# Transformer block: sliding-window and differential attention, then top-4 mixture of experts

A Trainium2 kernel in raw Bass, and a series of changes to it. Each change is traced through the code, then its result is given.

The kernel runs two halves one after the other, each with hand-written streams for the engines that are ordered against each other by semaphores. The attention half normalises `x`, projects it in five column chunks, and walks 64 units of two attention kinds, with TensorE doing scores, turns of the probabilities and products, and ScalarE and VectorE evacuating PSUM. The expert half adds the output projection into `x2`, computes router logits, builds a list of (expert, rows) items, and adds the gated `b2` product into `x2` before storing it to `acc_d`. A loop over the items gathers rows, applies the two expert matmuls and scatters with an add into `acc_d`, after which a final norm writes the output. TensorE's `b2_product` and VectorE's `add_b2` exchange two PSUM banks through `b2_done` and `acc_ready`.

## The inputs

The reference program's inputs, by name, type and shape:

~~~text
x: float32 [1, 1024, 1024]
attn_norm_g: float32 [1, 1024]
w_in: float32 [1, 1024, 4352]
b_in: float32 [1, 4352]
swa_sinks: float32 [1, 8]
diff_lambda_q1: float32 [1, 64]
diff_lambda_k1: float32 [1, 64]
diff_lambda_q2: float32 [1, 64]
diff_lambda_k2: float32 [1, 64]
diff_subln_g: float32 [1, 128]
w_swa_out: float32 [1, 512, 1024]
w_diff_out: float32 [1, 512, 1024]
w_o: float32 [1, 1024, 1024]
ffn_norm_g: float32 [1, 1024]
router_w: float32 [1, 1024, 32]
router_b: float32 [1, 32]
w1: float32 [1, 32, 1024, 2048]
b1: float32 [1, 32, 2048]
w2: float32 [1, 32, 1024, 1024]
b2: float32 [1, 32, 1024]
final_norm_g: float32 [1024]
~~~

## The kernel

This version passes the check below. Parts that the changes do not touch are left out, as marked.

~~~python
import numpy as np
from contextlib import ExitStack
import concourse.bass as bass
from concourse import mybir
F32 = mybir.dt.float32
BF16 = mybir.dt.bfloat16
I32 = mybir.dt.int32
U32 = mybir.dt.uint32
ALU = mybir.AluOpType
ACT = mybir.ActivationFunctionType
AX = mybir.AxisListType
P = 128
D = 1024
S = 1024
NT = S // P
KD = D // P
HD = 64
SWA_HEADS, SWA_KV = 8, 2
DIFF_HEADS = 4
NEXP, TOPK = 32, 4
FF = 1024
EPS = 1e-5
ATT_SCALE = HD ** -0.5
LAM_INIT = 0.8 - 0.6
NEG = -1.0e30
C_QA, C_KA, C_VA, C_QB, C_KB, C_VB, C_GA, C_GB, C_END = 0, 512, 640, 768, 1280, 1792, 2304, 3328, 4352
NCAT = C_GA
CHUNKS = [(C_QA, 512), (C_KA, 256), (C_QB, 512), (C_KB, 512), (C_VB, 512)]
TURNED_CHUNKS = 4
UNITS = [(kind, i, j) for i in range(NT) for j in range(4) for kind in ("swa", "diff")]
NU = len(UNITS)
# ... lines 32 to 43 left out
def units_before(kind, u):
    return sum(1 for x in UNITS[:u] if x[0] == kind)
def keys_of(unit):
    kind, i, _ = unit
    if kind == "diff":
        return list(range(i + 1))
    return [i - 1, i] if i else [0]
def program(nc, a):
    with ExitStack() as kept:
        tabs_s = kept.enter_context(nc.sbuf_tensor("tabs_s", [P, 3 * P], F32))
        reg_h = kept.enter_context(nc.sbuf_tensor("reg_h", [P, 8192], F32))
        reg_r = kept.enter_context(nc.sbuf_tensor("reg_r", [P, 3 * 8192], F32))
        x_back = kept.enter_context(nc.semaphore("x_back"))
        attention_half(nc, a, tabs_s, reg_h, reg_r, x_back)
        expert_half(nc, a, tabs_s, reg_h, reg_r, x_back)
def attention_half(nc, a, tabs_s, reg_h, reg_r, x_back):
# ... lines 60 to 63 left out
    with ctx:
        def sb(name, shape, dt=F32):
            return ctx.enter_context(nc.sbuf_tensor(name, shape, dt))
        def sem(name):
            return ctx.enter_context(nc.semaphore(name))
        pair = [ctx.enter_context(nc.psum_tensor(f"pair{i}", [P, 1024], F32)) for i in range(2)]
        bank = [pair[i // 2][:, 512 * (i % 2):512 * (i % 2 + 1)] for i in range(4)]
        bank += [ctx.enter_context(nc.psum_tensor(f"bank{i}", [P, 512], F32))[:, :] for i in range(4, 8)]
# ... lines 72 to 82 left out
        subln = sb("subln", [P, 2 * HD])
        early = sb("early", [P, D + NCAT + 2 * NT * HD])
        g1_b = early[:, 0:D]
        bias_b = early[:, D:D + NCAT]
        cos_s = early[:, D + NCAT:D + NCAT + NT * HD].rearrange("p (t d) -> p t d", t=NT)
        sin_s = early[:, D + NCAT + NT * HD:].rearrange("p (t d) -> p t d", t=NT)
        reg_qa = sb("reg_qa", [P, 4096])
        reg_qb = sb("reg_qb", [P, 4096])
# ... lines 91 to 118 left out
        ring = [reg_ka[:, 0:1024], reg_ka[:, 1024:2048], reg_g[:, 0:1024], reg_g[:, 1024:2048]]
        sg = [[early[:, (2 * b + c) * 512:(2 * b + c + 1) * 512] for c in range(2)] for b in range(2)]
        first_in, rope_in, late_in = sem("first_in"), sem("rope_in"), sem("late_in")
        x_in = [sem("x_in0"), sem("x_in1")]
        rms_ready = sem("rms_ready")
# ... lines 124 to 130 left out
        score_ready, max_ready, exp_ready = sem("score_ready"), sem("max_ready"), sem("exp_ready")
        mix_ready, p_turned = sem("mix_ready"), sem("p_turned")
        pT_act, pT_dve = sem("pT_act"), sem("pT_dve")
        pv_ready, o_taken = sem("pv_ready"), sem("o_taken")
        subln_rms, subln_done = sem("subln_rms"), sem("subln_done")
        o_turned, oaT_ready, obT_ready = sem("o_turned"), sem("oaT_ready"), sem("obT_ready")
        wsd_in, wo_in = sem("wsd_in"), sem("wo_in")
        gw_in = [sem(f"gw_in{i}") for i in range(4)]
        gate_ready, gate_sig, y_ready, mix_done = sem("gate_ready"), sem("gate_sig"), sem("y_ready"), sem("mix_done")
        x_d = a["x"][0].rearrange("(t p) n -> t p n", p=P)
        w_in_d = a["w_in"][0].rearrange("(k p) n -> p k n", p=P)
        N_FIRST, N_ROPE, N_LATE = 2 * 16, 2 * 16, 10 * 16
        NPROJ = len(CHUNKS) * NT
        block = ctx.enter_context(nc.Block())
        @block.sync
        def _(sp):
            sp.dma_start(xin[0], x_d[0]).then_inc(x_in[0], 16)
            sp.dma_start(g1_b, a["attn_norm_g"][0].partition_broadcast(P)).then_inc(first_in, 16)
            sp.dma_start(tabs_s[:, :], tabs_d).then_inc(first_in, 16)
            sp.dma_start(xin[1], x_d[1]).then_inc(x_in[1], 16)
            def load_chunk(c):
                at, n = CHUNKS[c]
                if c >= 2:
                    sp.wait_ge(proj_done, NT * (c - 1))
                sp.dma_start(wch[c % 2][:, 0:8 * n].rearrange("p (k n) -> p k n", k=KD),
                             w_in_d[:, :, at:at + n]).then_inc(w_in_s[c % 2], 16)
            load_chunk(0)
            for t in range(2, NT):
                sp.wait_ge(h_ready, t - 1)
                sp.dma_start(xin[t % 2], x_d[t]).then_inc(x_in[t % 2], 16)
                if t == 3:
                    sp.dma_start(early[:, D + NCAT:], rope_d).then_inc(rope_in, 16)
                    sp.dma_start(bias_b, a["b_in"][0, 0:NCAT].partition_broadcast(P)).then_inc(rope_in, 16)
            load_chunk(1)
            for n, name in enumerate(("diff_lambda_q1", "diff_lambda_k1", "diff_lambda_q2", "diff_lambda_k2")):
                sp.dma_start(lamv[:, n * HD:(n + 1) * HD], a[name][0].partition_broadcast(P)).then_inc(late_in, 16)
            sp.dma_start(subln[:, :], a["diff_subln_g"][0].partition_broadcast(P)).then_inc(late_in, 16)
            sp.dma_start(sinks, a["swa_sinks"][0].partition_broadcast(P)).then_inc(late_in, 16)
            with nc.allow_non_contiguous_dma(reason="2048 gate biases, one for a partition"):
                for n in range(4):
                    sp.dma_start(gate_bias[:, 4 * n:4 * n + 4],
                                 a["b_in"][0, C_GA + 512 * n:C_GA + 512 * (n + 1)].rearrange("(k p) -> p k", p=P)).then_inc(late_in, 16)
            for c in range(2, len(CHUNKS)):
                load_chunk(c)
            w_ga_gb = [a["w_in"][0, :, at:at + D].rearrange("(k p) n -> p k n", p=P) for at in (C_GA, C_GB)]
            sp.wait_ge(pv_ready, NU)
            def load_gate(g):
                if g >= 4:
                    d, br = (g - 4) // 2, g % 2
                    sp.wait_ge(gate_ready, 4 * d + 3 + br)
                d, br = g // 2, g % 2
                sp.dma_start(ring[g % 4].rearrange("p (k n) -> p k n", k=KD),
                             w_ga_gb[br][:, :, d * P:(d + 1) * P]).then_inc(gw_in[g % 4], 16)
            for g in range(2):
                load_gate(g)
            w_swa = a["w_swa_out"][0].rearrange("(g j d) n -> g d j n", g=2, j=4)
            sp.wait_ge(o_taken, NU)
            for g in range(2):
                sp.dma_start(w_sd[64 * g:64 * g + 64, 0, :, :], w_swa[g]).then_inc(wsd_in, 16)
            sp.dma_start(w_sd[:, 1, :, :], a["w_diff_out"][0].rearrange("(j p) n -> p j n", p=P)).then_inc(wsd_in, 16)
            for g in range(2, 4):
                load_gate(g)
            sp.dma_start(wo_s, a["w_o"][0].rearrange("(k p) n -> p k n", p=P)).then_inc(wo_in, 16)
            for g in range(4, 2 * KD):
                load_gate(g)
            sp.wait_ge(gate_ready, 4 * KD)
            sp.dma_start(x2, a["x"][0].rearrange("(t p) n -> p t n", p=P)).then_inc(x_back, 16)
        @block.scalar
        def _(act):
            def norm_rms(t):
                act.wait_ge(x_in[t % 2], 16 * (t // 2 + 1))
                act.activation(junk, xin[t % 2], ACT.Square, accum_out=ss1[:, t:t + 1])
                act.drain()
                act.activation(rms1[:, t:t + 1], ss1[:, t:t + 1], ACT.Sqrt, bias=eps_c, scale=1.0 / D).then_inc(rms_ready, 1)
            def store_h(t):
                act.wait_ge(h_turned, 2 * t + 1)
                act.activation(hT[:, 0:4, t * P:(t + 1) * P], bank[4 + 2 * (t % 2)][:, :].rearrange("p (k n) -> p k n", k=4),
                               ACT.Copy).then_inc(hT_act, 1)
            act.wait_ge(lam_dot, 1)
            def store_qk(n):
# ... lines 211 to 214 left out
                if c == 1:
                    act.activation(kaT[:, blk], b[:, 0:P], ACT.Copy).then_inc(qk_stored, 1)
                else:
                    dst = {0: qaT, 2: qbT, 3: kbT}[c]
                    act.activation(dst[:, :, blk], b[:, :].rearrange("p (j n) -> p j n", j=4), ACT.Copy).then_inc(qk_stored, 1)
# ... lines 220 to 230 left out
            def exps(u):
                kind, i, j = UNITS[u]
                n = len(keys_of(UNITS[u])) * P
                for c in range(2):
                    act.wait_ge(max_ready, 2 * u + c + 1)
                    if c == 0 and u >= 2:
                        act.wait_ge(p_turned, 2 * (u - 1))
                    s = 2 * (u % 2) + c
                    act.activation(probs[u % 2][c][:, 0:n], pair[c][:, 0:n], ACT.Exp, bias=nm[:, s:s + 1],
# ... lines 240 to 243 left out
            def store_p(u):
                kind = UNITS[u][0]
                n = len(keys_of(UNITS[u])) * P * (2 if kind == "swa" else 1)
                act.wait_ge(p_turned, 2 * u + 1)
                if u >= 2:
                    act.wait_ge(pv_ready, u - 1)
                w = min(n, 512)
                act.activation(pT[u % 2][:, 0:w], bank[4][:, 0:w], ACT.Copy).then_inc(pT_act, 1)
            act.wait_ge(late_in, N_LATE)
# ... lines 253 to 271 left out
        def _(dve):
# ... lines 273 to 281 left out
            def store_h(t):
                dve.wait_ge(h_turned, 2 * t + 2)
                dve.tensor_copy(hT[:, 4:8, t * P:(t + 1) * P],
                                bank[5 + 2 * (t % 2)][:, :].rearrange("p (k n) -> p k n", k=4)).then_inc(hT_dve, 1)
            def bias_and_rope(n):
                c, t = divmod(n, NT)
                at, w = CHUNKS[c]
                if n == 0:
                    dve.wait_ge(rope_in, N_ROPE)
                dve.wait_ge(proj_done, n + 1)
                b = bank[n % 2]
                if c == 4:
                    dve.tensor_tensor(vb[:, t, :], b[:, :], bias_b[:, at:at + w], ALU.add).then_inc(proj_taken, 1)
                    return
                w = P if c == 1 else 512
                if c == 1:
                    dve.tensor_tensor(va[:, t, :], b[:, P:2 * P], bias_b[:, at + P:at + 2 * P], ALU.add)
                x = biased[n % 2]
                dve.tensor_tensor(x[:, 0:w], b[:, 0:w], bias_b[:, at:at + w], ALU.add).then_inc(proj_taken, 1)
                dve.drain()
                heads = w // HD
# ... lines 303 to 342 left out
            def maxima(u):
                kind, i, j = UNITS[u]
                keys = keys_of(UNITS[u])
                for c in range(2):
# ... lines 347 to 355 left out
                    if kind == "swa":
                        head = j + 4 * c
                        dve.tensor_scalar(nm[:, s:s + 1], mx[:, s:s + 1], -ATT_SCALE, neg_sinks[:, head:head + 1],
                                          ALU.mult, ALU.min).then_inc(max_ready, 1)
                    elif n > masked:
                        dve.tensor_scalar(nm[:, s:s + 1], mx[:, s:s + 1], coef[:, c:c + 1], -ATT_SCALE, ALU.max, ALU.mult).then_inc(max_ready, 1)
                    else:
                        dve.tensor_scalar(nm[:, s:s + 1], mx[:, s:s + 1], -ATT_SCALE, None, ALU.mult).then_inc(max_ready, 1)
            def exp_count(u):
                return 2 * u + 2 * units_before("swa", u)
# ... lines 366 to 384 left out
            def store_p(u):
                kind, i, j = UNITS[u]
                n = len(keys_of(UNITS[u])) * P
                if kind == "swa" or n <= 512:
                    return
                dve.wait_ge(p_turned, 2 * u + 2)
                if u >= 2:
                    dve.wait_ge(pv_ready, u - 1)
# ... lines 393 to 442 left out
        def _(pe):
            pe.wait_ge(first_in, N_FIRST)
            def turn_h(t):
                pe.wait_ge(h_ready, t + 1)
                for half in range(2):
                    if t >= 2:
                        pe.wait_ge(hT_act if half == 0 else hT_dve, t - 1)
                    for k in range(4):
                        ins = pe.transpose(bank[4 + 2 * (t % 2) + half][:, k * P:(k + 1) * P],
# ... lines 452 to 467 left out
            def turn_rope(n):
# ... lines 469 to 472 left out
                if n >= 2:
                    pe.wait_ge(qk_stored, n - 1)
                for j in range(1 if c == 1 else 4):
                    ins = pe.transpose(bank[2 + n % 2][:, j * P:(j + 1) * P], roped[n % 2][:, j * P:(j + 1) * P], ident)
                ins.then_inc(rope_turned, 1)
# ... lines 478 to 487 left out
            def scores(u):
                kind, i, j = UNITS[u]
                keys = keys_of(UNITS[u])
                k0, n = keys[0] * P, len(keys) * P
                for c in range(2):
                    if u >= 1:
                        sinks_too = UNITS[u - 1][0] == "swa"
                        pe.wait_ge(exp_ready, 2 * (u - 1) + 2 * units_before("swa", u - 1) + (1 if c == 0 else 3 if sinks_too else 2))
                    q = (qaT if kind == "swa" else qbT)[64 * c:64 * c + 64, j, i * P:(i + 1) * P]
                    kk = (kaT[64 * c:64 * c + 64, :] if kind == "swa" else kbT[64 * c:64 * c + 64, j, :])
                    for h in range(0, n, 512):
                        w = min(512, n - h)
                        ins = pe.matmul(pair[c][:, h:h + w], q, kk[:, k0 + h:k0 + h + w], start=True, stop=True)
                    ins.then_inc(score_ready, 1)
            def turn_p(u):
                kind, i, j = UNITS[u]
                n = len(keys_of(UNITS[u]))
                pe.wait_ge(mix_ready, u + 1)
                if u >= 1:
                    pe.wait_ge(pT_act, u)
                    done = sum(1 for x in UNITS[:u] if x[0] == "diff" and len(keys_of(x)) > 4)
                    if done:
                        pe.wait_ge(pT_dve, done)
                tiles = [(c, m) for c in range(2) for m in range(n)] if kind == "swa" else [(0, m) for m in range(n)]
                for at, (c, m) in enumerate(tiles):
                    ins = pe.transpose(bank[4 + at // 4][:, (at % 4) * P:(at % 4 + 1) * P],
                                       probs[u % 2][c][:, m * P:(m + 1) * P], ident)
                    if at == min(3, len(tiles) - 1):
                        ins.then_inc(p_turned, 1)
                        ins = None
                if ins is None:
                    pe.drain()
                    pe.sem_inc(p_turned, 1)
                else:
                    ins.then_inc(p_turned, 1)
            def product(u):
                kind, i, j = UNITS[u]
                keys = keys_of(UNITS[u])
                pe.wait_ge(pT_act, u + 1)
                done = sum(1 for x in UNITS[:u + 1] if x[0] == "diff" and len(keys_of(x)) > 4)
                if done:
                    pe.wait_ge(pT_dve, done)
                if u >= 2:
                    pe.wait_ge(o_taken, u - 1)
                o = bank[6 + u % 2]
                if kind == "swa":
                    for c in range(2):
                        for m, kt in enumerate(keys):
                            at = c * len(keys) + m
                            ins = pe.matmul(o[:, c * HD:(c + 1) * HD], pT[u % 2][:, at * P:(at + 1) * P],
                                            va[:, kt, c * HD:(c + 1) * HD], start=(m == 0), stop=(m == len(keys) - 1))
                else:
                    for m, kt in enumerate(keys):
                        ins = pe.matmul(o[:, 0:P], pT[u % 2][:, m * P:(m + 1) * P], vb[:, kt, j * P:(j + 1) * P],
                                        start=(m == 0), stop=(m == len(keys) - 1))
                ins.then_inc(pv_ready, 1)
            pe.wait_ge(qk_stored, TURNED_CHUNKS * NT)
            pe.wait_ge(proj_taken, NPROJ)
            for u in range(NU + 2):
# ... lines 547 to 552 left out
            for i in range(NT):
                if i >= 2:
                    pe.wait_ge(oaT_ready, i - 1)
                else:
                    pe.wait_ge(o_taken, NU)
                for j in range(4):
# ... lines 559 to 591 left out
CAP = 384
CT = CAP // P
VARIANTS = [96] + list(range(128, CAP + 1, 16))
EXTRA = NEXP + (S * TOPK) // (CAP + 1)
NLIST = 48
CANDS = 2 * NEXP
ROWS = S + CAP
PIECES = 4
PC = FF // PIECES
SWIGLU_LIMIT, SWIGLU_ALPHA = 7.0, 1.702
# ... lines 602 to 620 left out
def expert_half(nc, a, tabs_s, reg_h, reg_r, x_back):
# ... lines 622 to 625 left out
    xn_d = nc.dram_tensor("xn_rows", [ROWS, D], F32, kind="Internal").ap()
    acc_d = nc.dram_tensor("acc_rows", [ROWS, D], F32, kind="Internal").ap()
    with ExitStack() as ctx:
        def sb(name, shape, dt=F32):
            return ctx.enter_context(nc.sbuf_tensor(name, shape, dt))
        def sem(name):
            return ctx.enter_context(nc.semaphore(name))
        bank = [ctx.enter_context(nc.psum_tensor(f"xbank{i}", [P, 512], F32)) for i in range(8)]
# ... lines 634 to 743 left out
        def item(eng, what, i):
            return eng.value_load(listi[0:1, what, bass.ds(i, 1)], min_val=0, max_val=(NEXP - 1, CAP)[what])
        def items(eng):
            eng.wait_ge(list_ready, 1)
            return eng.value_load(nitem[0:1, 0:1], min_val=NEXP, max_val=EXTRA)
# ... lines 749 to 753 left out
        def _(sp):
            sp.dma_start(fcs[:, :], fc_d).then_inc(route_in, 16)
            sp.dma_start(g2_b, a["ffn_norm_g"][0].partition_broadcast(P)).then_inc(route_in, 16)
            sp.dma_start(rw, a["router_w"][0].rearrange("(k p) e -> p k e", p=P)).then_inc(route_in, 16)
            sp.dma_start(rb_b, a["router_b"][0].partition_broadcast(P)).then_inc(route_in, 16)
            sp.dma_start(b1n, a["b1"][0]).then_inc(route_in, 16)
            sp.dma_start(b2n, a["b2"][0]).then_inc(route_in, 16)
            sp.wait_ge(setup, 2)
            for m in range(CT):
                sp.dma_start(xn_d[S + m * P:S + (m + 1) * P, :], zero).then_inc(zero_out, 16)
                sp.dma_start(acc_d[S + m * P:S + (m + 1) * P, :], zero).then_inc(zero_out, 16)
            def first_piece(q):
                for half in range(2):
                    sp.dma_start(w1r[:, q, :, half, :], w1_d[0, q, :, :, half, :]).then_inc(w1_in[q], 16)
            for q in range(PIECES // 2):
                first_piece(q)
            for t in range(NT):
                sp.wait_ge(xn_ready, t + 1)
                sp.dma_start(xn_d[t * P:(t + 1) * P, :], xn[t % 2]).then_inc(xn_out[t % 2], 16)
            sp.wait_ge(o_proj, 2 * NT)
            for q in range(PIECES // 2, PIECES):
                first_piece(q)
            for q in range(PIECES):
                sp.dma_start(w2r[:, q, :, :], w2_d[0, q]).then_inc(w2_in[q], 16)
            for t in range(NT):
                sp.wait_ge(acc_ready, 2 * (t + 1))
                sp.dma_start(acc_d[t * P:(t + 1) * P, :], x2[:, t, :]).then_inc(acc_out, 16)
            n_items = items(sp)
            with sp.Fori(0, EXTRA - 1) as i:
                with sp.If(i + 1 < n_items):
                    e = item(sp, 0, i + 1)
                    for q in range(PIECES):
                        sp.wait_ge(up_done, i * KD + (q + 1) * (KD // PIECES))
                        for half in range(2):
                            sp.dma_start(w1r[:, q, :, half, :],
                                         w1_d[bass.ds(e, 1), q, :, :, half, :].rearrange("o p k c -> (o p) k c")).then_inc(w1_in[q], 16)
                    for q in range(PIECES):
                        sp.wait_ge(down_done, i * KD + (q + 1) * (KD // PIECES))
                        sp.dma_start(w2r[:, q, :, :], w2_d[bass.ds(e, 1), q].rearrange("o p k c -> (o p) k c")).then_inc(w2_in[q], 16)
            sp.wait_ge(rows_added, n_items * (16 * CT) + 16)
            sp.dma_start(fin_g, a["final_norm_g"].partition_broadcast(P)).then_inc(f_g, 16)
            for t in range(NT):
                sp.dma_start(fin[t], acc_d[t * P:(t + 1) * P, :]).then_inc(f_in[t], 16)
            for t in range(NT):
                sp.wait_ge(f_ready, t + 1)
                sp.dma_start(fin_d[t], fin[t]).then_inc(f_out, 16)
            sp.wait_ge(f_out, 16 * NT)
        @block.gpsimd
        def _(pool):
            pool.dma_start(bcs[:, :], bc_d).then_inc(order_in, 16)
            def take_waits(before):
                pool.wait_ge(waits_taken, before)
                pool.tensor_tensor(spare[:, 8:9], fcs[0:1, 0:1], fcs[0:1, 1:2], ALU.add).then_inc(waits_taken, 1)
            pool.memset(spare[:, 8:9], 0.0).then_inc(waits_taken, 1)
            def gather(i_next, n):
                def rows(tiles):
                    pool.wait_ge(slots_ready, i_next + 1)
                    if not (isinstance(i_next, int) and i_next == 0):
                        pool.wait_ge(x_turned, CT * 2 * i_next)
                        take_waits(2 * i_next - 2 if isinstance(i_next, bass.RuntimeValue) else 1)
                    for m in range(tiles):
                        pool.indirect_dma_start(out=xg[:, m, :], out_offset=None, in_=xn_d,
                                                in_offset=bass.IndirectOffsetOnAxis(ap=idxg[:, m:m + 1].bitcast(U32), axis=0)).then_inc(rows_in, 16)
                    for m in range(tiles, CT):
                        pool.dma_start(spare[:, m:m + 1], fcs[0:1, m:m + 1]).then_inc(rows_in, 16)
                by_tiles(pool, n, rows)
            def scatter(i, n):
                def rows(tiles):
                    pool.wait_ge(sslots_ready, i + 1)
                    pool.wait_ge(yrow_act, CT * (i + 1) + 1)
                    pool.wait_ge(yrow_dve, CT * (i + 1) + 1)
                    take_waits(2 * i + 3)
                    for m in range(tiles):
                        pool.indirect_dma_start(out=acc_d, out_offset=bass.IndirectOffsetOnAxis(ap=idxs[:, m:m + 1].bitcast(U32), axis=0),
                                                in_=yrow[:, m, :], in_offset=None, compute_op=ALU.add).then_inc(rows_added, 16)
                    for m in range(tiles, CT):
                        pool.dma_start(spare[:, 4 + m:5 + m], fcs[0:1, m:m + 1]).then_inc(rows_added, 16)
                by_tiles(pool, n, rows)
            n_items = items(pool)
            for n in range(2):
                pool.wait_ge(xn_out[n], 16 * NT // 2)
            pool.wait_ge(zero_out, 32 * CT)
            pool.dma_start(spare[:, 9:10], fcs[0:1, 0:1]).then_inc(rows_added, 16)
            gather(0, item(pool, 1, 0))
            gather(1, item(pool, 1, 1))
            pool.wait_ge(acc_out, 16 * NT)
            with pool.Fori(0, EXTRA) as i:
                with pool.If(i < n_items):
                    n_now, n_next = item(pool, 1, i), item(pool, 1, i + 2)
                    gather(i + 2, n_next)
                    scatter(i, n_now)
        @block.scalar
        def _(act):
            act.wait_ge(setup, 1)
            def norm_rms(t):
                act.wait_ge(x2_done, 2 * (t + 1))
                act.activation(junk, x2[:, t, :], ACT.Square, accum_out=ss2[:, t:t + 1])
                act.drain()
                act.activation(rms2[:, t:t + 1], ss2[:, t:t + 1], ACT.Sqrt, bias=eps_c, scale=1.0 / D).then_inc(rms2_ready, 1)
            def store_xn(t):
                act.wait_ge(xn_turned, 2 * t + 1)
                if t >= 2:
                    act.wait_ge(logits_done, t - 1)
                act.activation(xnT[t % 2][:, 0:4, :], bank[4 + 2 * (t % 2)][:, :].rearrange("p (k n) -> p k n", k=4), ACT.Copy).then_inc(xnT_act, 1)
# ... lines 858 to 870 left out
            act.activation(gT[:, 512:1024], bank[5][0:NEXP, :], ACT.Copy).then_inc(gt_taken, 1)
            def turn_x(i_next, n):
                def tiles(nt):
                    for m in range(nt):
                        act.wait_ge(x_turned, i_next * 2 * CT + (2 * m + 1))
                        act.activation(xT[:, 0:4, m * P:(m + 1) * P], bank[(6, 0, 6)[m]][:, :].rearrange("p (k n) -> p k n", k=4), ACT.Copy).then_inc(xT_act, 1 + (CT - nt) * (m == nt - 1))
                by_tiles(act, n, tiles)
            def sigmoids(i, n):
                def body(nv):
                    for f in range(KD):
                        act.wait_ge(gate_ready, i * KD + (f + 1))
                        act.activation(sg[f % 2][:, 0:nv], gl[f % 2][:, 0:nv], ACT.Sigmoid, scale=SWIGLU_ALPHA).then_inc(sig_ready, 1)
                by_slots(act, n, body)
# ... lines 884 to 892 left out
            def weigh_y(i, n):
                def tiles(nt):
                    act.wait_ge(sslots_ready, i + 1)
                    if nt == 1:
# ... lines 897 to 919 left out
        def _(dve):
            dve.memset(eps_c, EPS).then_inc(setup, 1)
            dve.memset(zero, 0.0).then_inc(setup, 1)
            def residual(t):
                if t == 0:
                    dve.wait_ge(x_back, 16)
                for half in range(2):
                    v = x2[:, t, half * 512:(half + 1) * 512]
                    dve.wait_ge(o_proj, 2 * t + half + 1)
                    dve.tensor_tensor(v, v, bank[2 + half][:, :], ALU.add).then_inc(x2_done, 1)
            def norm(t):
                if t == 0:
                    dve.wait_ge(route_in, 6 * 16)
                    dve.wait_ge(order_in, 16)
                dve.wait_ge(rms2_ready, t + 1)
                dve.reciprocal(rstd2[:, t:t + 1], rms2[:, t:t + 1])
# ... lines 936 to 941 left out
            def store_xn(t):
                dve.wait_ge(xn_turned, 2 * t + 2)
                if t >= 2:
                    dve.wait_ge(logits_done, t - 1)
                dve.tensor_copy(xnT[t % 2][:, 4:8, :], bank[5 + 2 * (t % 2)][:, :].rearrange("p (k n) -> p k n", k=4)).then_inc(xnT_dve, 1)
# ... lines 947 to 975 left out
            for t in range(NT + 4):
# ... lines 977 to 984 left out
                if t < NT:
                    residual(t)
            def add_b2(ns):
                for n in ns:
                    t, half = n // 2, n % 2
                    dve.wait_ge(b2_done, n + 1)
                    v = x2[:, t, half * 512:(half + 1) * 512]
                    dve.tensor_tensor(v, v, bank[6 + n % 2][:, :], ALU.add).then_inc(acc_ready, 1)
# ... lines 993 to 997 left out
            dve.tensor_copy(gparts[:, :, :, 1], gres)
            dve.drain()
            dve.tensor_tensor(gres2, gres, gparts[:, :, :, 1], ALU.subtract)
            dve.drain()
            dve.tensor_copy(gparts[:, :, :, 2], gres2)
            dve.wait_ge(count_done, 1)
            rv = rankm[:, :, :].rearrange("p e t -> p t e")
            dve.tensor_scalar(rv, bank[2][:, 0:256].rearrange("p (t e) -> p t e", t=NT), 1.0, None, ALU.add)
            dve.drain()
            dve.tensor_tensor(rv, rv, maskf, ALU.mult)
            dve.drain()
            dve.tensor_scalar(rankm[:, :, :], rankm[:, :, :], -1.0, None, ALU.add)
            dve.memset(lists[:, :, :], 0.0)
            dve.drain()
            dve.tensor_copy(lists[:, 0, 0:NEXP], iota_e)
            dve.tensor_scalar(lists[:, 1, 0:NEXP], bank[2][:, 256:256 + NEXP], float(CAP), None, ALU.min)
            dve.tensor_copy(cand_n, bank[2][0:CANDS, 300:301])
            dve.drain()
            dve.tensor_tensor(cand_flag, cand_n, cand_first, ALU.is_gt)
            dve.tensor_scalar(cand_v[0:CANDS, 0, :], ones_f[0:CANDS, :], cand_exp, None, ALU.mult)
            dve.tensor_scalar(cand_v[0:CANDS, 2, :], ones_f[0:CANDS, :], cand_first, None, ALU.mult)
            dve.tensor_scalar(cand_n, cand_n, cand_first, float(CAP), ALU.subtract, ALU.min)
            dve.drain()
            dve.tensor_scalar(cand_v[0:CANDS, 1, :], ones_f[0:CANDS, :], cand_n, None, ALU.mult).then_inc(flag_ready, 1)
            add_b2(range(0, 2))
            dve.wait_ge(pos_done, 1)
            dve.tensor_copy(cand_pos, bank[0][0:CANDS, 0:1])
            dve.tensor_scalar(nitem[:, :], bank[0][:, 1:2], float(NEXP), None, ALU.add)
            dve.drain()
            dve.tensor_scalar(cand_hot[0:CANDS, :], iota_e[0:CANDS, 0:NLIST - NEXP], cand_pos, cand_flag, ALU.is_equal, ALU.mult).then_inc(cand_ready, 1)
            add_b2(range(2, 4))
            dve.wait_ge(list_done, 1)
            dve.tensor_copy(lists[:, :, NEXP:NLIST], bank[1][:, 0:3 * (NLIST - NEXP)].rearrange("p (v n) -> p v n", v=3))
            dve.drain()
            dve.tensor_copy(listi[:, :, :], lists[:, :, :]).then_inc(list_ready, 1)
            def slots(i_next):
                e = item(dve, 0, i_next)
                dve.tensor_copy(rk0, rankm[:, bass.ds(e, 1), :].rearrange("p o t -> p (o t)"))
                dve.tensor_copy(basec, lists[:, 2, bass.ds(i_next, 1)])
                dve.tensor_copy(gcur[:, :, 3:6], gparts[:, bass.ds(e, 1), :, :].rearrange("p o t v -> p (o t) v"))
                dve.drain()
                dve.tensor_scalar(rk, rk0, basec, None, ALU.subtract)
                dve.drain()
                for t in range(NT):
                    ins = dve.tensor_scalar(onehot[:, t, :], iota_s, rk[:, t:t + 1], None, ALU.is_equal)
                ins.then_inc(hot_ready, 1)
            def read_slots(i_next):
                dve.wait_ge(slots_done, i_next + 1)
                v = bank[5][:, 0:CT * 6].rearrange("p (m v) -> p m v", m=CT)
                dve.tensor_scalar(padf, v[:, :, 2], -1.0, 1.0, ALU.mult, ALU.add)
                dve.tensor_scalar(idxf, v[:, :, 0], float(P), None, ALU.mult)
                dve.tensor_copy(gateg, v[:, :, 3])
                dve.drain()
                dve.tensor_tensor(padf, padf, unused_row, ALU.mult)
                dve.tensor_tensor(idxf, idxf, v[:, :, 1], ALU.add)
                dve.tensor_tensor(gateg, gateg, v[:, :, 4], ALU.add)
                dve.drain()
                dve.tensor_tensor(gateg, gateg, v[:, :, 5], ALU.add)
                dve.tensor_tensor(idxf, idxf, padf, ALU.add)
                dve.drain()
                if not (isinstance(i_next, int) and i_next == 0):
                    dve.wait_ge(rows_in, 16 * CT * i_next)
                dve.tensor_copy(idxg, idxf).then_inc(slots_ready, 1)
            def turn_x(i_next, n):
                def tiles(nt):
                    for m in range(nt):
                        dve.wait_ge(x_turned, i_next * 2 * CT + (2 * m + 2))
                        dve.tensor_copy(xT[:, 4:8, m * P:(m + 1) * P], bank[(7, 1, 7)[m]][:, :].rearrange("p (k n) -> p k n", k=4)).then_inc(xT_dve, 1 + (CT - nt) * (m == nt - 1))
                by_tiles(dve, n, tiles)
            def swiglu(i, n):
                def body(nv):
                    for f in range(KD):
                        b = 2 * (f % 2)
                        g, u, s = gl[f % 2][:, 0:nv], ul[f % 2][:, 0:nv], sg[f % 2][:, 0:nv]
                        dve.wait_ge(up_done, i * KD + (f + 1))
                        dve.tensor_scalar(g, bank[b][:, 0:nv], b1c[:, f:f + 1], SWIGLU_LIMIT, ALU.add, ALU.min).then_inc(gate_ready, 1)
                        dve.tensor_scalar(u, bank[b + 1][:, 0:nv], b1c[:, KD + f:KD + f + 1], SWIGLU_LIMIT, ALU.add, ALU.min).then_inc(up_taken, 1)
                        dve.drain()
                        dve.tensor_scalar(u, u, -SWIGLU_LIMIT, 1.0, ALU.max, ALU.add)
# ... lines 1077 to 1082 left out
            def weigh_y(i, n):
                def tiles(nt):
                    if nt == 1:
                        dve.wait_ge(down_done, (i + 1) * KD)
                        dve.tensor_scalar(yrow[:, 0, 512:1024], bank[5][:, :], gates_s[:, 0:1], None, ALU.mult).then_inc(yrow_dve, CT)
                        return
                    for m in range(nt):
                        dve.wait_ge(y_turned, i * 2 * CT + (2 * m + 2))
                        dve.tensor_scalar(yrow[:, m, 512:1024], bank[(7, 5, 7)[m]][:, :], gates_s[:, m:m + 1], None, ALU.mult).then_inc(yrow_dve, 1 + (CT - nt) * (m == nt - 1))
                by_tiles(dve, n, tiles)
            def bias(j):
                e = item(dve, 0, j)
                dve.tensor_copy(b1c, b1T[:, bass.ds(e, 1), :].rearrange("p o f -> p (o f)"))
                dve.drain()
            def pass_on():
                dve.tensor_copy(idxa, idxg)
                dve.tensor_copy(gatea, gateg)
                dve.drain()
            def keep_slots(i):
                dve.wait_ge(rows_added, 16 * CT * i + 16)
                dve.tensor_copy(idxs, idxa)
                dve.tensor_copy(gates_s, gatea).then_inc(sslots_ready, 1)
                dve.drain()
            n_items = items(dve)
            dve.sem_inc(yrow_dve, 1)
            slots(0)
            add_b2(range(4, 6))
            read_slots(0)
            add_b2(range(6, 10))
            pass_on()
            slots(1)
            add_b2(range(10, 2 * NT))
            turn_x(0, item(dve, 1, 0))
            dve.wait_ge(zero_out, 32 * CT)
            dve.memset(yT[:, :, :], 0.0)
            dve.memset(actT[:, :, VARIANTS[0]:P], 0.0)
            read_slots(1)
            slots(2)
            dve.wait_ge(b1_taken, 1)
            bias(0)
            dve.wait_ge(acc_out, 16 * NT)
            with dve.Fori(0, EXTRA) as i:
                with dve.If(i < n_items):
                    n_now, n_next = item(dve, 1, i), item(dve, 1, i + 1)
                    swiglu(i, n_now)
                    keep_slots(i)
                    pass_on()
                    read_slots(i + 2)
                    turn_x(i + 1, n_next)
                    bias(i + 1)
                    slots(i + 3)
                    weigh_y(i, n_now)
            dve.wait_ge(f_g, 16)
            for t in range(NT):
                dve.wait_ge(f_rms, t + 1)
                dve.reciprocal(rstd3[:, t:t + 1], rms3[:, t:t + 1])
                dve.drain()
                dve.scalar_tensor_tensor(out=fin[t], in0=fin[t], scalar=rstd3[:, t:t + 1], in1=fin_g,
                                         op0=ALU.mult, op1=ALU.mult).then_inc(f_ready, 1)
        @block.tensor
        def _(pe):
            def turn_xn(t):
                pe.wait_ge(xn_ready, t + 1)
                for half in range(2):
                    if t >= 2:
                        pe.wait_ge(xnT_act if half == 0 else xnT_dve, t - 1)
                    for k in range(4):
                        ins = pe.transpose(bank[4 + 2 * (t % 2) + half][:, k * P:(k + 1) * P],
                                           xn[t % 2][:, (4 * half + k) * P:(4 * half + k + 1) * P], ident)
                    ins.then_inc(xn_turned, 1)
            def logits(t):
                if t == 0:
                    pe.wait_ge(route_in, 6 * 16)
                    pe.wait_ge(order_in, 16)
                pe.wait_ge(xnT_act, t + 1)
                pe.wait_ge(xnT_dve, t + 1)
                if t >= 2:
                    pe.wait_ge(logits_taken, t - 1)
                for k in range(KD):
                    ins = pe.matmul(bank[t % 2][:, 0:NEXP], xnT[t % 2][:, k, :], rw[:, k, :], start=(k == 0), stop=(k == KD - 1))
                ins.then_inc(logits_done, 1)
            def out_product(t):
                for half in range(2):
                    if t:
                        pe.wait_ge(x2_done, 2 * t - 1 + half)
                    for k in range(KD):
                        ins = pe.matmul(bank[2 + half][:, :], mixT[:, k, t * P:(t + 1) * P], wo_s[:, k, half * 512:(half + 1) * 512],
                                        start=(k == 0), stop=(k == KD - 1))
                    ins.then_inc(o_proj, 1)
            for t in range(NT + 2):
                if t < NT:
                    out_product(t)
                if 1 <= t <= NT:
                    turn_xn(t - 1)
                if t >= 2:
                    logits(t - 2)
            pe.wait_ge(x2_done, 2 * NT)
            for f in range(2 * KD):
# ... lines 1181 to 1183 left out
            for t in range(NT):
                for s in range(t + 1):
                    pe.matmul(bank[2][:, t * NEXP:(t + 1) * NEXP], ones_b if s < t else tri, maskb[:, s, 0:NEXP], start=(s == 0), stop=(s == t))
            for t in range(NT):
                pe.matmul(bank[2][:, 256:256 + NEXP], ones_b, maskb[:, t, 0:NEXP], start=(t == 0), stop=(t == NT - 1))
# ... lines 1189 to 1194 left out
            def b2_product(ns):
                for n in ns:
                    t, half = n // 2, n % 2
                    if n >= 2:
                        pe.wait_ge(acc_ready, n - 1)
                    pe.matmul(bank[6 + n % 2][:, :], gT[:, t * P:(t + 1) * P], b2n[:, half * 512:(half + 1) * 512],
                              start=True, stop=True).then_inc(b2_done, 1)
# ... lines 1202 to 1211 left out
            ins.then_inc(list_done, 1)
            def slots(i_next):
                pe.wait_ge(hot_ready, i_next + 1)
                for m in range(CT):
                    for t in range(NT):
                        ins = pe.matmul(bank[5][:, m * 6:(m + 1) * 6], onehot[:, t, m * P:(m + 1) * P], gcur[:, t, :],
                                        start=(t == 0), stop=(t == NT - 1))
                ins.then_inc(slots_done, 1)
            def turn_x(i_next, n):
                pe.wait_ge(rows_in, (i_next + 1) * 16 * CT)
                def tiles(nt):
                    for m in range(nt):
                        if m == 1 and not isinstance(i_next, int):
                            pe.wait_ge(up_taken, i_next * KD - 1)
                        if m == 2:
                            pe.wait_ge(xT_act, i_next * CT + 1)
                            pe.wait_ge(xT_dve, i_next * CT + 1)
                        for k in range(KD):
                            ins = pe.transpose(bank[(6, 0, 6)[m] + k // 4][:, (k % 4) * P:(k % 4 + 1) * P], xg[:, m, k * P:(k + 1) * P], ident)
                            if k % 4 == 3:
                                ins.then_inc(x_turned, 1 + 2 * (CT - nt) * (m == nt - 1 and k == KD - 1))
                by_tiles(pe, n, tiles)
            def up(i, n):
                pe.wait_ge(xT_act, (i + 1) * CT)
# ... lines 1236 to 1277 left out
            def turn_y(i, n):
                def tiles(nt):
                    if nt == 1:
                        pe.sem_inc(y_turned, 2 * CT)
# ... lines 1282 to 1318 left out
_INS = ["x", "attn_norm_g", "w_in", "b_in", "swa_sinks", "diff_lambda_q1", "diff_lambda_k1", "diff_lambda_q2", "diff_lambda_k2",
        "diff_subln_g", "w_swa_out", "w_diff_out", "w_o", "ffn_norm_g", "router_w", "router_b", "w1", "b1", "w2", "b2", "final_norm_g"]
def kernel(**inputs):
# ... lines 1322 to 1325 left out
    for name in _INS:
        v = np.ascontiguousarray(inputs[name])
        arrays[f"in_{name}"] = v
        args[name] = nc.dram_tensor(f"in_{name}", v.shape, mybir.dt.from_np(v.dtype), kind="ExternalInput").ap()
    args["out"] = nc.dram_tensor("out_rows", (1, S, D), F32, kind="ExternalOutput").ap()
# ... lines 1331 to 1334 left out
~~~

## The check

Each version is built for the chip and then run in the instruction-level simulator with its race detector on. The run must end, and the outputs must be finite and agree with the reference within bounds. A version can fail by a data race (a PSUM bank conflict among them), a semaphore race, a deadlock, NaN or inf, wrong values, a read of memory that it has not written, or a refusal by the build. The simulator fills memory that was never written with NaN and refuses most reads of bytes that still belong to an earlier tile.

## Change 1, to the kernel above

~~~diff
--- before.py
+++ after.py
@@ -512,14 +512,10 @@
                 for at, (c, m) in enumerate(tiles):
                     ins = pe.transpose(bank[4 + at // 4][:, (at % 4) * P:(at % 4 + 1) * P],
                                        probs[u % 2][c][:, m * P:(m + 1) * P], ident)
-                    if at == min(3, len(tiles) - 1):
+                    if at == len(tiles) - 1:
+                        ins.then_inc(p_turned, 1 if at > 3 else 2)
+                    elif at == 3:
                         ins.then_inc(p_turned, 1)
-                        ins = None
-                if ins is None:
-                    pe.drain()
-                    pe.sem_inc(p_turned, 1)
-                else:
-                    ins.then_inc(p_turned, 1)
             def product(u):
                 kind, i, j = UNITS[u]
                 keys = keys_of(UNITS[u])
@@ -1141,6 +1137,8 @@
                                          op0=ALU.mult, op1=ALU.mult).then_inc(f_ready, 1)
         @block.tensor
         def _(pe):
+            pe.wait_ge(route_in, 6 * 16)
+            pe.wait_ge(order_in, 16)
             def turn_xn(t):
                 pe.wait_ge(xn_ready, t + 1)
                 for half in range(2):
@@ -1151,9 +1149,6 @@
                                            xn[t % 2][:, (4 * half + k) * P:(4 * half + k + 1) * P], ident)
                     ins.then_inc(xn_turned, 1)
             def logits(t):
-                if t == 0:
-                    pe.wait_ge(route_in, 6 * 16)
-                    pe.wait_ge(order_in, 16)
                 pe.wait_ge(xnT_act, t + 1)
                 pe.wait_ge(xnT_dve, t + 1)
                 if t >= 2:
~~~

The change rewrites how `turn_p` increments `p_turned`, dropping the trailing drain and `sem_inc`, and moves the TensorE waits on `route_in` and `order_in` from `logits(0)` to the top of the expert half's stream. Two things are to be checked: whether every unit raises `p_turned` by two in the steps its waiters count, and whether the `route_in` and `order_in` loads complete without any later TensorE work.

`tiles` holds 2 or 4 entries for a "swa" unit and `i + 1`, from 1 to 8, for a "diff" unit. With four or fewer, `at == len(tiles) - 1` is tested first, also when `at` is 3, and that transpose adds 2. With five to eight, `at == 3` adds 1 and the last transpose adds 1. Every unit adds 2. The Trainium skill's page "TensorE: Matmul & The Clock Gate" states that matmuls complete in program order and that a transpose is one, so an increment covers the tiles before it. ScalarE's `store_p` waits `2 * u + 1` for the tiles of `bank[4]`, VectorE's waits `2 * u + 2` only beyond 512 columns, and `exps` waits `2 * (u - 1)`, the end of unit `u - 2`. All three counts still mean what they did, without the drain.

The six `route_in` loads open SyncE's stream in the expert half, ahead of `sp.wait_ge(setup, 2)`, and the `bcs` load opens GpSimd's. TensorE's attention work precedes the moved waits. Counts 96 and 16 therefore arrive with no later TensorE instruction, and `logits` still follows them.

Verdict: it passes the check.

Result: the version passed the check.

## Change 2, to the kernel above

~~~diff
--- before.py
+++ after.py
@@ -155,12 +155,11 @@
                 sp.dma_start(wch[c % 2][:, 0:8 * n].rearrange("p (k n) -> p k n", k=KD),
                              w_in_d[:, :, at:at + n]).then_inc(w_in_s[c % 2], 16)
             load_chunk(0)
+            sp.dma_start(early[:, D + NCAT:], rope_d).then_inc(rope_in, 16)
+            sp.dma_start(bias_b, a["b_in"][0, 0:NCAT].partition_broadcast(P)).then_inc(rope_in, 16)
             for t in range(2, NT):
                 sp.wait_ge(h_ready, t - 1)
                 sp.dma_start(xin[t % 2], x_d[t]).then_inc(x_in[t % 2], 16)
-                if t == 3:
-                    sp.dma_start(early[:, D + NCAT:], rope_d).then_inc(rope_in, 16)
-                    sp.dma_start(bias_b, a["b_in"][0, 0:NCAT].partition_broadcast(P)).then_inc(rope_in, 16)
             load_chunk(1)
             for n, name in enumerate(("diff_lambda_q1", "diff_lambda_k1", "diff_lambda_q2", "diff_lambda_k2")):
                 sp.dma_start(lamv[:, n * HD:(n + 1) * HD], a[name][0].partition_broadcast(P)).then_inc(late_in, 16)
~~~

The change issues the `rope_d` and `bias_b` loads right after `load_chunk(0)` instead of inside the `x` tile loop at `t == 3`. Two things are to be checked: whether `bias_and_rope` reads `bias_b`, `cos_s` and `sin_s` only after `rope_in` counts both loads, and whether nothing else uses the bytes of `early[:, D:]` between the new issue point and the old one.

Each of the two loads adds 16 to `rope_in`, and `N_ROPE` is `2 * 16`. The Trainium skill's page "DMA: Bandwidth & Descriptors" states that a DMA's data has landed only with its full 16, so 32 needs both loads whole, in whichever order they finish. VectorE runs `dve.wait_ge(rope_in, N_ROPE)` at `n == 0`, ahead of its first read of `bias_b`, and the later chunks follow in its stream. The new issue point changes neither the count nor that wait, and no wait stands before it, since `load_chunk(0)` skips its own for `c < 2`.

`bias_b` is columns 1024 to 3328 of `early`, and `rope_d` fills 3328 to 4352. `g1_b`, which may still be loading, is 0 to 1024, so the three destinations are disjoint. The gate buffers `sg[1]` cover 1024 to 2048. Gate weights are loaded only after `sp.wait_ge(pv_ready, NU)`, and TensorE raises `pv_ready` only after `pe.wait_ge(proj_taken, NPROJ)`, when every biased chunk has been taken. Both issue points lie ahead of that, so the bytes are free in the window between them.

Verdict: it passes the check.

Result: the version passed the check.

## Change 3, to the kernel above

~~~diff
--- before.py
+++ after.py
@@ -1019,18 +1019,16 @@
             dve.tensor_scalar(cand_n, cand_n, cand_first, float(CAP), ALU.subtract, ALU.min)
             dve.drain()
             dve.tensor_scalar(cand_v[0:CANDS, 1, :], ones_f[0:CANDS, :], cand_n, None, ALU.mult).then_inc(flag_ready, 1)
-            add_b2(range(0, 2))
             dve.wait_ge(pos_done, 1)
             dve.tensor_copy(cand_pos, bank[0][0:CANDS, 0:1])
             dve.tensor_scalar(nitem[:, :], bank[0][:, 1:2], float(NEXP), None, ALU.add)
             dve.drain()
             dve.tensor_scalar(cand_hot[0:CANDS, :], iota_e[0:CANDS, 0:NLIST - NEXP], cand_pos, cand_flag, ALU.is_equal, ALU.mult).then_inc(cand_ready, 1)
-            add_b2(range(2, 4))
             dve.wait_ge(list_done, 1)
             dve.tensor_copy(lists[:, :, NEXP:NLIST], bank[1][:, 0:3 * (NLIST - NEXP)].rearrange("p (v n) -> p v n", v=3))
             dve.drain()
             dve.tensor_copy(listi[:, :, :], lists[:, :, :]).then_inc(list_ready, 1)
-            def slots(i_next):
+            def slots(i_next, cond=None):
                 e = item(dve, 0, i_next)
                 dve.tensor_copy(rk0, rankm[:, bass.ds(e, 1), :].rearrange("p o t -> p (o t)"))
                 dve.tensor_copy(basec, lists[:, 2, bass.ds(i_next, 1)])
~~~

The change removes the calls `add_b2(range(0, 2))` and `add_b2(range(2, 4))` from the VectorE stream and gives `slots` a `cond` parameter that its shown lines do not use. Two things are to be checked: whether `acc_ready` reaches every count that `b2_product` and the `acc_d` stores wait for, and whether every half row block of `x2` receives its `b2` product before it is stored.

`add_b2` raises `acc_ready` by 1 for each `n`, after `dve.wait_ge(b2_done, n + 1)`. With the calls for 0 to 3 gone, VectorE's first raise is for `n` of 4, in `add_b2(range(4, 6))`, behind `dve.wait_ge(list_done, 1)` and a `b2_done` of 5. On TensorE, `b2_product` waits for `acc_ready` of `n - 1` whenever `n >= 2`. At `acc_ready` 0 only products 0 and 1 can issue, so `b2_done` stops at 2 and TensorE is held at product 2, which needs 1.

If the matmul raising `list_done` stands behind that product, VectorE is held at `list_done`; if it stands ahead, VectorE is held at `b2_done` 5. In either order VectorE waits for TensorE, and TensorE waits for the `acc_ready` that VectorE has yet to raise.

The removed calls cover `t` of 0 and 1, so those four half blocks never get their `b2` product. The remaining calls total 2 + 4 + 6 = 12, while the last `acc_d` store waits for 16. This second fault is met later, because no store passes even its first wait for 2. The streams deadlock.

Verdict: it deadlocks.

Result: the version deadlocked.

~~~text
DeadlockException: Deadlock detected!
simulate(): machine quiescent with 26 timeline(s) still parked — deadlock:
  Core 0: DVE waits for PE, PE waits for DVE.
  The program has branches, so an instruction said to be still to come may never run.
  Core 0: DVE is stuck at I-7560 (TensorCopy, kernel.py:1028): list_done (Sem165) is 0 and must be >= 1. PE I-10286 (Matmult, kernel.py:1209) would add 1, but comes 4 instructions after I-10280, where PE is stuck.
  Core 0: PE is stuck at I-10280 (Matmult, kernel.py:1198): acc_ready (Sem170) is 0 and must be >= 1. DVE I-7610 (TensorTensor, kernel.py:992) would add 1, but comes 25 instructions after I-7560, where DVE is stuck; 11 more instructions would add to it.
[cut]
~~~

## Change 4, on top of change 1

~~~diff
--- before.py
+++ after.py
@@ -1015,13 +1015,11 @@
             dve.tensor_scalar(cand_n, cand_n, cand_first, float(CAP), ALU.subtract, ALU.min)
             dve.drain()
             dve.tensor_scalar(cand_v[0:CANDS, 1, :], ones_f[0:CANDS, :], cand_n, None, ALU.mult).then_inc(flag_ready, 1)
-            add_b2(range(0, 2))
             dve.wait_ge(pos_done, 1)
             dve.tensor_copy(cand_pos, bank[0][0:CANDS, 0:1])
             dve.tensor_scalar(nitem[:, :], bank[0][:, 1:2], float(NEXP), None, ALU.add)
             dve.drain()
             dve.tensor_scalar(cand_hot[0:CANDS, :], iota_e[0:CANDS, 0:NLIST - NEXP], cand_pos, cand_flag, ALU.is_equal, ALU.mult).then_inc(cand_ready, 1)
-            add_b2(range(2, 4))
             dve.wait_ge(list_done, 1)
             dve.tensor_copy(lists[:, :, NEXP:NLIST], bank[1][:, 0:3 * (NLIST - NEXP)].rearrange("p (v n) -> p v n", v=3))
             dve.drain()
@@ -1137,8 +1135,6 @@
                                          op0=ALU.mult, op1=ALU.mult).then_inc(f_ready, 1)
         @block.tensor
         def _(pe):
-            pe.wait_ge(route_in, 6 * 16)
-            pe.wait_ge(order_in, 16)
             def turn_xn(t):
                 pe.wait_ge(xn_ready, t + 1)
                 for half in range(2):
@@ -1149,6 +1145,9 @@
                                            xn[t % 2][:, (4 * half + k) * P:(4 * half + k + 1) * P], ident)
                     ins.then_inc(xn_turned, 1)
             def logits(t):
+                if t == 0:
+                    pe.wait_ge(route_in, 6 * 16)
+                    pe.wait_ge(order_in, 16)
                 pe.wait_ge(xnT_act, t + 1)
                 pe.wait_ge(xnT_dve, t + 1)
                 if t >= 2:
~~~

The change returns the TensorE waits on `route_in` and `order_in` to `logits(0)` and removes the calls `add_b2(range(0, 2))` and `add_b2(range(2, 4))`. Two things are to be checked: whether no TensorE instruction ahead of `logits(0)` reads what those loads write, and whether the remaining `add_b2` calls consume the `b2_product` results in the order and number that `b2_done` and `acc_ready` require.

Ahead of `logits(0)`, TensorE issues `out_product` for `t` of 0 to 2 and `turn_xn` for 0 and 1. The products read `mixT` and `wo_s`, and the turns read `xn` behind `xn_ready`, and `ident`. The loads write `fcs`, `g2_b`, `rw`, `rb_b`, `b1n`, `b2n` and `bcs`. `rw` is read in `logits`, after both returned waits, and the first kernel, which passes, has the waits in this place too, so it is in order.

`b2_product` alternates `bank[6 + n % 2]` and, from `n` of 2 on, waits for `acc_ready` of `n - 1`. Only `add_b2(range(4, 6))`, `add_b2(range(6, 10))` and `add_b2(range(10, 2 * NT))` remain, all placed after `dve.wait_ge(list_done, 1)`. The first of them waits for `b2_done` of 5.

With `acc_ready` at 0, TensorE can issue products 0 and 1 and is held at product 2, which needs 1. If `list_done` is raised behind that product, VectorE is held at `list_done`; if ahead, it is held at `b2_done` 5 against a count of 2. Either way neither engine can move. Behind the circle lies a second fault: 12 raises in all against the last `acc_d` store's 16. The streams deadlock.

Verdict: it deadlocks.

Result: the version deadlocked.

~~~text
DeadlockException: Deadlock detected!
simulate(): machine quiescent with 26 timeline(s) still parked — deadlock:
  Core 0: DVE waits for PE, PE waits for DVE.
  The program has branches, so an instruction said to be still to come may never run.
  Core 0: DVE is stuck at I-7464 (TensorCopy, kernel.py:1024): list_done (Sem165) is 0 and must be >= 1. PE I-10190 (Matmult, kernel.py:1205) would add 1, but comes 4 instructions after I-10184, where PE is stuck.
  Core 0: PE is stuck at I-10184 (Matmult, kernel.py:1194): acc_ready (Sem170) is 0 and must be >= 1. DVE I-7514 (TensorTensor, kernel.py:988) would add 1, but comes 25 instructions after I-7464, where DVE is stuck; 11 more instructions would add to it.
[cut]
~~~

## Change 5, to the kernel above

~~~diff
--- before.py
+++ after.py
@@ -1141,6 +1141,8 @@
                                          op0=ALU.mult, op1=ALU.mult).then_inc(f_ready, 1)
         @block.tensor
         def _(pe):
+            pe.wait_ge(route_in, 6 * 16)
+            pe.wait_ge(order_in, 16)
             def turn_xn(t):
                 pe.wait_ge(xn_ready, t + 1)
                 for half in range(2):
@@ -1151,9 +1153,6 @@
                                            xn[t % 2][:, (4 * half + k) * P:(4 * half + k + 1) * P], ident)
                     ins.then_inc(xn_turned, 1)
             def logits(t):
-                if t == 0:
-                    pe.wait_ge(route_in, 6 * 16)
-                    pe.wait_ge(order_in, 16)
                 pe.wait_ge(xnT_act, t + 1)
                 pe.wait_ge(xnT_dve, t + 1)
                 if t >= 2:
~~~

The change moves the TensorE waits on `route_in` and `order_in` from `logits(0)` to the start of the expert half's TensorE stream, ahead of `out_product(0)`. Two things are to be checked: whether all six `route_in` loads and the `order_in` load can finish before TensorE issues anything in this half, and whether every TensorE read of `rw` and the other loaded tables still follows the waits.

SyncE's stream in the expert half begins with six `dma_start` lines, from `fcs` to `b2n`, each adding 16 to `route_in`; its first wait, `sp.wait_ge(setup, 2)`, comes after them. GpSimd's stream begins with the `bcs` load, which adds 16 to `order_in`. The Trainium skill's page "DMA: Bandwidth & Descriptors" states that DMA engines do not wait on semaphores; only the issuing sequencer does. SyncE's last attention wait, `gate_ready` of `4 * KD`, rests on attention work that precedes TensorE's stream here. So `route_in` reaches 96 and `order_in` reaches 16 while TensorE stands at its two waits, and `out_product(0)` then issues.

TensorE passes both waits once, before anything else in this half. `out_product` and `turn_xn` follow, then `logits(0)`, which reads `rw` behind its own `xnT_act` and `xnT_dve` waits. The count matmuls into `bank[2]`, with `ones_b` and `tri`, and `b2_product`, with `b2n`, come after the logits. A wait placed earlier in the same stream orders every read that the later one ordered. The loads are complete before each of these reads.

Verdict: it passes the check.

Result: the version passed the check.
